# A change to a kernel

A Trainium2 kernel in raw Bass. Each change is traced through the code before it is run; then its result is given, and at the end why.

## The inputs

From the reference program:

~~~python
D_MODEL = 1024
BATCH = 1
SEQ = 256
DEPTH = 2
GRID_W = 64
CTX_LEN = 256
RMS_EPS = 1e-6
N_MOD = 9
FFN_HIDDEN = 2816
GM_GROUPS = 4
GM_WIDTH = 512
GM_CHUNK = 128
DN_HEADS = 4
DN_HEAD_DIM = 128
DN_WIDTH = DN_HEADS * DN_HEAD_DIM
DN_CONV = 5
DN_CHUNK = 64
MLA_HEADS = 8
MLA_NOPE = 64
MLA_ROPE = 32
MLA_QK = MLA_NOPE + MLA_ROPE
MLA_V = 64
MLA_WIDTH = MLA_HEADS * MLA_V
MLA_Q_LORA = 384
MLA_KV_LORA = 256
Q_BLOCK = 128
ROPE_BASE = 10000.0
N_BRANCH = 3
IN_SPLITS = (2 * GM_WIDTH, 3 * DN_WIDTH, DN_WIDTH, 4 * DN_HEADS, MLA_Q_LORA, MLA_KV_LORA + MLA_ROPE, N_BRANCH * D_MODEL)
IN_WIDTH = sum(IN_SPLITS)
kernel_name = 'hybrid_gmlp_deltanet_mla_prefix_dit'
_drawn_inputs = setup_inputs
def setup_inputs(seed: int = 0) -> dict:
    key = jax.random.key(seed)
    keys = iter(jax.random.split(key, 48))
    f32 = jnp.float32
    L, D = DEPTH, D_MODEL
    def nrm(shape, scale):
        return jax.random.normal(next(keys), shape, f32) * scale
    def gain(shape):
        return 1.0 + 0.05 * jax.random.normal(next(keys), shape, f32)
    dt = jnp.exp(jax.random.uniform(next(keys), (L, 2, DN_HEADS), f32, math.log(1e-3), math.log(1e-1)))
    a_log = jnp.log(jax.random.uniform(next(keys), (L, 2, DN_HEADS), f32, 1.0, 16.0))
    return {
        'x': nrm((BATCH, SEQ, D), 1.0),
        'c': nrm((BATCH, D), 1.0),
        'ctx': nrm((BATCH, CTX_LEN, D), 1.0),
        'c_ctx': nrm((D,), 1.0),
        'ada_w': nrm((L, D, N_MOD * D), D ** -0.5),
        'ada_b': nrm((L, N_MOD * D), 0.02),
        'ffn1_norm': gain((L, D)),
        'ffn1_w_gu': nrm((L, D, 2 * FFN_HIDDEN), D ** -0.5),
        'ffn1_w_down': nrm((L, FFN_HIDDEN, D), FFN_HIDDEN ** -0.5),
        'mix_norm': gain((L, D)),
        'w_in': nrm((L, D, IN_WIDTH), D ** -0.5),
        'gm_ln': gain((L, GM_WIDTH)),
        'gm_ws': nrm((L, GM_GROUPS, GM_CHUNK, GM_CHUNK), GM_CHUNK ** -0.5),
        'gm_bs': 1.0 + nrm((L, GM_GROUPS, GM_CHUNK), 0.1),
        'dn_conv': nrm((L, DN_CONV, 3 * DN_WIDTH), DN_CONV ** -0.5),
        'dn_a_log': a_log,
        'dn_dt_bias': jnp.log(jnp.expm1(dt)),
        'dn_out_norm': gain((L, DN_HEAD_DIM)),
        'mla_q_norm': gain((L, MLA_Q_LORA)),
        'mla_w_uq': nrm((L, MLA_Q_LORA, MLA_HEADS * MLA_QK), MLA_Q_LORA ** -0.5),
        'mla_kv_norm': gain((L, MLA_KV_LORA)),
        'mla_w_ukv': nrm((L, MLA_KV_LORA, MLA_HEADS * (MLA_NOPE + MLA_V)), MLA_KV_LORA ** -0.5),
        'mla_qk_norm_q': gain((L, MLA_QK)),
        'mla_qk_norm_k': gain((L, MLA_QK)),
        'w_branch_gm': nrm((L, GM_WIDTH, D), GM_WIDTH ** -0.5),
        'w_branch_dn': nrm((L, DN_WIDTH, D), DN_WIDTH ** -0.5),
        'w_branch_mla': nrm((L, MLA_WIDTH, D), MLA_WIDTH ** -0.5),
        'w_out': nrm((L, D, D), D ** -0.5),
        'ffn2_norm': gain((L, D)),
        'ffn2_w_gu': nrm((L, D, 2 * FFN_HIDDEN), D ** -0.5),
        'ffn2_w_down': nrm((L, FFN_HIDDEN, D), FFN_HIDDEN ** -0.5),
    }
def setup_inputs(seed=0):
    import zlib
    import numpy as np
    out = dict(_drawn_inputs(seed))
    spreads = {}
    factors = {'gm_ln': 3.185,
     'dn_out_norm': 3.54,
     'mla_q_norm': 8.0,
     'mla_kv_norm': 7.604,
     'mla_qk_norm_q': 8.0,
     'mla_qk_norm_k': 8.0}
    for name, (base, spread) in spreads.items():
        noise = np.random.default_rng([zlib.crc32(name.encode()), seed]).standard_normal(out[name].shape)
        drawn = base * np.exp(spread * noise) if base else spread * noise
        out[name] = jnp.asarray(drawn.astype(out[name].dtype))
    for name, factor in factors.items():
        out[name] = (out[name] * factor).astype(out[name].dtype)
    return out
~~~

## The kernel

This version passes the check below. Parts that the changes do not touch are left out, as marked.

~~~python
from contextlib import ExitStack
import numpy as np
import concourse.bass as bass
from concourse import mybir
F32 = mybir.dt.float32
F32R = mybir.dt.float32r
ACT = mybir.ActivationFunctionType
ALU = mybir.AluOpType
AX = mybir.AxisListType
P = 128
D = 1024
DC = D // P
SEQ = 256
CTX = 256
T = SEQ + CTX
DEPTH = 2
FFN = 2816
FC = FFN // P
# ... lines 19 to 21 left out
HEADS = 4
MH = 8
NOPE = 64
ROPE = 32
QK = NOPE + ROPE
# ... lines 27 to 31 left out
UNIT = 256
PANEL = 8 * UNIT
RING = 3
# ... lines 35 to 59 left out
    def put(name, a, rows=slice(0, P)):
# ... lines 61 to 80 left out
    half = ROPE // 2
# ... lines 82 to 94 left out
    def half(a):
        if pending:
            out.append(np.concatenate([pending.pop(), a.reshape(P, -1)], axis=1))
        else:
            pending.append(a.reshape(P, -1))
# ... lines 100 to 103 left out
        for part in parts:
# ... lines 105 to 113 left out
    def std(w, c0):
        chunk(w, c0)
        chunk(w, c0 + P)
# ... lines 117 to 120 left out
    def ffn(l, f, carry):
        gu, down = inp[f"ffn{f + 1}_w_gu"][l], inp[f"ffn{f + 1}_w_down"][l]
        a = ADA_FIRST
        for i in range(FC // 2):
            for main in (2 * i * P, FFN + 2 * i * P):
                std(gu, main)
                if carry is not None:
                    ada(carry, a)
                    a += 1
        for g in range(4):
            for s in range(3):
                std(down[s * D:(s + 1) * D], 2 * g * P)
                if carry is not None and (3 * g + s) % 2 == 0:
                    ada(carry, a)
                    a += 1
        assert carry is None or a == ADA_PANELS
# ... lines 137 to 149 left out
        last = np.zeros((D, UNIT), np.float32)
# ... lines 151 to 186 left out
        def put(name, a, rows=slice(0, P)):
# ... lines 188 to 206 left out
    both = [np.concatenate([inp["ada_b"][l], inp["ffn1_norm"][l], inp["mix_norm"][l], inp["ffn2_norm"][l]])
            for l in range(DEPTH)]
# ... lines 209 to 216 left out
    def ffn(l, f, carry):
        a = ADA_FIRST
        start[l, "gu", f] = len(out)
        for i in range(FC):
            out.append("split")
            if carry is not None:
                ada(carry, a)
                a += 1
        start[l, "down", f] = len(out)
        for q in range(12):
            out.append("split")
            if carry is not None and q % 2 == 0:
                ada(carry, a)
                a += 1
# ... lines 231 to 249 left out
KINDS, START, ADA_AT = panel_kinds()
# ... lines 251 to 254 left out
    def add(key, who):
        number[key] = len(owner)
        owner.append(who)
# ... lines 258 to 302 left out
def backbone(nc, wts, par_d, cst_d, mod_d, x_d, c_d, out_d):
    number, owner, counts = product_owners()
    split_before = np.cumsum([0] + [k == "split" for k in KINDS]).tolist()
    with ExitStack() as ctx:
        def sb(name, shape, dt=F32):
            return ctx.enter_context(nc.sbuf_tensor(name, shape, dt))
        def sem(name):
            return ctx.enter_context(nc.semaphore(name))
# ... lines 311 to 314 left out
        u_hi = sb("u_hi", [P, DC, T], F32R)
        u_lo = sb("u_lo", [P, DC, T], F32R)
        sq = sb("sq", [P, 4, T])
        rt = sb("rt", [P, 2, T])
        par = sb("par", [P, NPAR])
        cst = sb("cst", [P, NCST])
        cond = sb("cond", [P, DC, 2])
        cond32 = sb("cond32", [P, DC, 32])
        ada_turned = sb("ada_turned", [P, 256])
        mod_par = sb("mod_par", [P, DEPTH, 96])
# ... lines 325 to 330 stand in the diff
        def at(name, slot, n, dt=F32):
            return nc.alloc_sbuf_tensor_at(name, [P, n, T], dt, offset=base + slot * SLOT)
        h_hi = at("hidden_hi", 0, FC, F32R)
        h_lo = at("hidden_lo", FC, FC, F32R)
# ... lines 335 to 338 left out
        m_hi = at("m_hi", 0, DC, F32R)
        m_lo = at("m_lo", DC, DC, F32R)
# ... lines 341 to 368 left out
        S = view(16, 2)
# ... lines 370 to 407 left out
        eps = small[:, 228:229]
        out_eps, query_eps = small[:, 229:230], small[:, 230:231]
        key_norm, inverse = [small[:, a:a + 16].rearrange("p (t c) -> p t c", c=HEADS) for a in (240, 192)]
        out_root = small[:, 192:208].rearrange("p (c t) -> p c t", c=HEADS)
        bank = [ctx.enter_context(nc.psum_tensor(f"bank{i}", [P, 512], F32)) for i in range(8)]
        def C(name, rows=slice(0, P)):
# ... lines 414 to 418 left out
        ident, ones = C("ident"), C("ones")
# ... lines 420 to 434 left out
        u_rounded = sem("u_rounded")
# ... lines 436 to 441 left out
        y_rest_ready = sem("y_rest_ready")
        m_rounded = sem("m_rounded")
        cond_ready = sem("cond_ready")
        cond_zeroed = sem("cond_zeroed")
# ... lines 446 to 455 stand in the diff
        gmv_stats_ready = sem("gmv_stats_ready")
        gmv_root_ready = sem("gmv_root_ready")
        ya_ready = sem("ya_ready")
        borders_zeroed = sem("borders_zeroed")
# ... lines 460 to 518 left out
        m_rest_ready = sem("m_rest_ready")
# ... lines 520 to 526 left out
        class Steps:
            def __init__(self, eng, s):
                self.eng, self.s, self.n = eng, s, 0
            def __call__(self, ins):
                ins.then_inc(self.s, 1)
                self.n += 1
# ... lines 533 to 556 stand in the diff
        ROOTED = [0, 4 + 2 * 4]
        TURNED = [0, 2 * 4 + 2 * 4]
        def halves(nt):
            return [(0, slice(0, SEQ)), (1, slice(SEQ, T))][:nt // SEQ]
        def count_after(q, who):
            return counts[who][q + 1]
        def wait_drained(eng, key):
            q = number[key] if isinstance(key, tuple) else key
            eng.wait_ge(drained[owner[q]], count_after(q, owner[q]))
        def wait_product(eng, key):
            eng.wait_ge(product_made, number[key] + 1)
        def bank_of(key):
            return bank[number[key] % 4]
# ... lines 570 to 573 left out
        BEFORE, BEHIND = [LOW, HIGH], [HIGH, LOW]
# ... lines 575 to 581 left out
        class Splits:
# ... lines 583 to 593 left out
            def upto(self, n):
                while self.n < len(SPLITS) and SPLITS[self.n] < n:
                    self.next()
        @block.sync
        def _(sp):
# ... lines 599 to 615 left out
        def _(pool):
# ... lines 617 to 621 left out
            for l in range(DEPTH):
# ... lines 623 to 627 left out
                for j in range(4):
# ... lines 629 to 640 left out
                    for d in range(2):
                        rows = BEFORE[d]
# ... lines 643 to 648 left out
                        pool.tensor_tensor(beside[rows, :, :], beside[rows, :, :], factor,
                                           ALU.mult).then_inc(beside_ready[d], 1)
        @block.scalar
        def _(act):
            step = Steps(act, act_step)
            def round_panel(n, sb):
                for part in range(2):
                    b = 2 * sb + part
                    if part == 0:
                        act.wait_ge(panel_in[n % RING], 16 * (n // RING + 1))
                    if b >= HALVES:
# ... lines 660 to 697 stand in the diff
                h0 = FC * (2 * l + f)
                def pair(i):
                    def rounded(c):
                        act.wait_ge(drained["v"], v0 + 2 * i + c + 1)
                        act.activation(h_hi[:, 2 * i + c, 0:w], sg[:, c, 0:w], ACT.Copy).then_inc(hidden_rounded, 1)
                    def gate(c):
                        act.wait_ge(product_made, q0 + 1 + 4 * i + c)
                        if i:
                            act.wait_ge(hidden_ready, h0 + 2 * i + c - 1)
                        act.activation(sg[:, c, 0:w], bank[(q0 + c) % 4][:, 0:w], ACT.Silu).then_inc(drained["a"], 1)
                    splits.next()
                    gate(0)
                    gate(1)
                    splits.next()
                    rounded(0)
                    rounded(1)
                splits.upto(START[l, "gu", f] + 1)
                for i in range(FC // 2):
                    pair(i)
                splits.past((l, "down", f), 22)
            act.wait_ge(cond_in, 16)
            step(act.activation(cond[:, :, :], cond[:, :, :], ACT.Silu))
            step.wait()
# ... lines 721 to 726 left out
            for l in range(DEPTH):
                w = width(l)
                nt = w // P
# ... lines 730 to 738 stand in the diff
                    wait_product(act, (l, "gmu", c))
                    act.activation(ya[:, c, 0:w], bank_of((l, "gmu", c))[:, 0:w],
                                   ACT.Gelu_apprx_tanh).then_inc(drained["a"], 1)
                for p in range(2):
                    splits.upto(START[l, "gmv"] + p + 2)
                    for t in range(nt):
                        wait_product(act, (l, "gmv", p, t))
                        act.activation(gv[:, t, p * UNIT:(p + 1) * UNIT], bank_of((l, "gmv", p, t))[:, 0:UNIT],
                                       ACT.Gelu_apprx_tanh).then_inc(drained["a"], 1)
                act.wait_ge(gmv_stats_ready, l + 1)
                act.activation(lnr[:, 0:nt], mv[:, 0:nt, 1], ACT.Sqrt, bias=eps[:, :]).then_inc(gmv_root_ready, 1)
# ... lines 750 to 754 left out
                def latent_root(n, dst, tiles, size):
                    act.wait_ge(latent_summed, 2 * l + n + 1)
                    act.activation(dst[:, 0:tiles], bank[7][:, 4 * n:4 * n + tiles], ACT.Sqrt, bias=eps[:, :],
                                   scale=1.0 / size).then_inc(latent_rooted, 1)
# ... lines 759 to 773 left out
                def token_tile(key, n, scale, cols, dst):
# ... lines 775 to 777 left out
                    act.activation(sq[:, n % 4, 0:cols], bank_of(key)[:, 0:cols], ACT.Square,
                                   scale=scale).then_inc(tok_squared, 1)
# ... lines 780 to 948 left out
                for j in range(4):
# ... lines 950 to 966 left out
                    for d in range(2):
                        rows, cols = BEFORE[d], BEHIND[d]
# ... lines 969 to 987 left out
                act.activation(out_root[:, :, 0:nt], bank[4][:, 0:16].rearrange("p (c t) -> p c t", c=HEADS)[:, :, 0:nt], ACT.Sqrt,
                               bias=out_eps, scale=1.0 / P).then_inc(outs_rooted, 1)
# ... lines 990 to 992 left out
                for pair in range(DC // 2):
                    h0 = pair * 9
                    for b in range(3):
                        for c in range(2):
# ... lines 997 to 1001 left out
                            act.activation(sig[:, 2 * b + c, 0:w], bank_of(key)[:, 0:w],
                                           ACT.Sigmoid).then_inc(drained["a"], 1)
# ... lines 1004 to 1006 left out
                    for b in range(3):
                        splits.past((l, "merge"), h0 + 6 + b)
                    for c in range(2):
                        act.wait_ge(m_added, DC * l + 2 * pair + c + 1)
# ... lines 1011 to 1017 stand in the diff
            class Weights:
                def __init__(self):
                    self.n, self.part = 0, 0
                    self.release, self.left, self.following = None, None, None
# ... lines 1022 to 1042 left out
                def half(self, width=P):
                    if self.part == 0:
                        self.skip()
                    n, part = self.n, self.part
                    assert KINDS[n] == "split"
                    sb = split_before[n]
                    self.part = 1 - part
                    if part == 0:
                        pe.wait_ge(first_rest_ready, sb + 1)
                        self.left = self.release
                        self.release = None
                    else:
                        pe.wait_ge(panel_left[n % RING], n // RING + 1)
                        self.n += 1
                        self.left = None
                    self.following = None
                    b = 2 * sb + part
                    self.owed, self.unreported, self.count = self.unreported, 1, 0
                    return [x[:, b % HALVES, :].rearrange("p (k n) -> p k n", n=width) for x in (w_hi, w_lo)]
# ... lines 1062 to 1079 left out
            weights = Weights()
            def free_bank(key):
                q = number[key]
                if q >= 4:
                    wait_drained(pe, q - 4)
# ... lines 1085 to 1089 left out
            def split_matmul(out, lhs, rhs, start, stop):
                for n, (a, b) in enumerate(((0, 0), (1, 0), (0, 1))):
                    last = weights.used(pe.matmul(out, lhs[a], rhs[b], start=start and n == 0, stop=stop and n == 2))
                return last
# ... lines 1094 to 1109 left out
            def ada_sums(l, n):
# ... lines 1111 to 1113 left out
                conditions = ada_conditions(l, n)
                for s in range(conditions):
                    total = ada_home(l, n)[s].rearrange("p a (j n) -> p (a j) n", n=256)
                    for j in range(4):
# ... lines 1118 to 1131 stand in the diff
                    free_bank(key)
                    for k in range(DC):
                        if ready is not None:
                            pe.wait_ge(ready, base + k + 1)
                        last = split_matmul(bank_of(key)[:, 0:w], [x[:, k, :] for x in w2],
# ... lines 1137 to 1162 stand in the diff
                    pair(i)
                    if carry is not None and i % 2:
                        ada_sums(carry, 2 + i // 2)
                hid = (h_hi, h_lo)
                for g in range(4):
                    for s in range(3):
                        for c in range(2):
                            w2 = weights.half()
                            key = (l, "down", f, 2 * g + c)
                            if g == 0 and c == 0:
# ... lines 1173 to 1178 stand in the diff
                            if s == 2:
                                last.then_inc(product_made, 1)
                            if carry is not None and (g, s, c) in ((1, 0, 1), (3, 2, 0)):
                                ada_sums(carry, 7 if g == 1 else 8)
            pe.wait_ge(cond_ready, 1)
# ... lines 1184 to 1202 stand in the diff
                        w2 = weights.half(UNIT)
                        for t in range(nt):
                            key = (l, "gmv", p, t)
                            if part == 0:
# ... lines 1207 to 1211 left out
                            if part == 1:
                                last.then_inc(product_made, 1)
# ... lines 1214 to 1471 left out
                for i in range(HEADS):
                    pe.wait_ge(outs_squared, HEADS * l + i + 1)
                    for t in range(nt):
                        total = bank[4][:, 4 * i + t:4 * i + t + 1]
# ... lines 1476 to 1478 left out
                def spread_root(i):
# ... lines 1480 to 1482 left out
                    for t in range(nt):
                        last = pe.matmul(bank[5 + i % 2][:, t * P:(t + 1) * P], out_root[:, i, t:t + 1].to_broadcast([P, P]),
                                         ident, start=True, stop=True)
                    last.then_inc(outs_spread, 1)
                for gq in range(4):
# ... lines 1488 to 1495 left out
                    for b in range(3):
                        w2 = weights.half(UNIT)
                        if gq == 0:
                            pe.wait_ge(y_rest_ready, 3 * (l + 1))
                        for c in range(2):
                            key = (l, "branch", 2 * gq + c, b)
                            free_bank(key)
                            for k in range(4):
                                last = split_matmul(bank_of(key)[:, 0:w], [x[:, k, c * P:(c + 1) * P] for x in w2],
                                                    [x[b][:, k, 0:w] for x in (y_hi, y_lo)], k == 0, k == 3)
# ... lines 1506 to 1516 stand in the diff
            tt, ts, stt = dve.tensor_tensor, dve.tensor_scalar, dve.scalar_tensor_tensor
            ada_panels = iter([n for n, kind in enumerate(KINDS) if kind == "ada"] + [N_PANELS])
            ada_of = {at: key for key, at in ADA_AT.items()}
            next_ada = next(ada_panels)
            def ada_products(at):
# ... lines 1522 to 1526 left out
                dve.wait_ge(panel_in[at % RING], 16 * (at // RING + 1))
                panel = ring[:, at % RING * PANEL:(at % RING + 1) * PANEL].rearrange("p (k a t) -> p k a t", k=2, a=2)
                conditions = ada_conditions(l, n)
                made = [None, None]
# ... lines 1531 to 1533 left out
                for kk in range(2):
                    k = 2 * i + kk
                    for s in range(conditions):
                        total = ada_home(l, n)[s]
# ... lines 1538 to 1550 left out
                else:
                    last.then_inc(panel_left[at % RING], 1)
            def rest_of_panel(n, sb):
# ... lines 1554 to 1557 left out
                for part in range(2):
                    b = 2 * sb + part
                    dve.wait_ge(weights_rounded, b + 1)
                    tt(w_lo[:, b % HALVES, :], half_source(n % RING, part),
# ... lines 1562 to 1579 stand in the diff
                    last = tt(total, total, fresh, ALU.add)
                    if k < DC - 2:
# ... lines 1582 to 1616 stand in the diff
                    at = ADA_AT[l, UNIT_PANELS * n + UNIT_PANELS - 1]
                    dve.wait_ge(panel_left[at % RING], at // RING + 1)
                else:
                    dve.wait_ge(ada_summed, unit - 1)
                dve.transpose(ada_turned[:, :], bank[7 - unit % 2][:, 0:256]).then_inc(ada_read, 1)
                dve.wait_ge(ada_read, unit + 1)
                m = mods[:, l, n * DC:(n + 1) * DC, :]
                step(tt(m, ada_turned[:, :].rearrange("p (c s) -> p c s", s=32)[:, :, 0:2],
                        mod_par[:, l, n * DC:(n + 1) * DC].unsqueeze(2).to_broadcast([P, DC, 2]), ALU.add))
                step.wait()
                i, what = divmod(n, 3)
                if what == 1:
                    step(stt(scales[:, l, i, :, :], m, 1.0,
                             mod_par[:, l, 72 + i * DC:72 + (i + 1) * DC].unsqueeze(2).to_broadcast([P, DC, 2]),
                             ALU.add, ALU.mult))
                    step.wait()
                elif n in (2, 8):
# ... lines 1634 to 1648 stand in the diff
                h0 = FC * (2 * l + f)
                def pair(i):
                    def up(c):
                        dve.wait_ge(product_made, q0 + 4 * i + 3 + c)
                        dve.wait_ge(drained["a"], a0 + 2 * i + c + 1)
                        tt(sg[:, c, 0:w], sg[:, c, 0:w], bank[(q0 + 2 + c) % 4][:, 0:w],
                           ALU.mult).then_inc(drained["v"], 1)
                    def rest(c):
                        dve.wait_ge(hidden_rounded, h0 + 2 * i + c + 1)
                        tt(h_lo[:, 2 * i + c, 0:w], sg[:, c, 0:w], h_hi[:, 2 * i + c, 0:w].bitcast(F32),
                           ALU.subtract).then_inc(hidden_ready, 1)
# ... lines 1660 to 1663 left out
                    rest(1)
                splits.upto(START[l, "gu", f] + 1)
                for i in range(FC // 2):
# ... lines 1667 to 1679 stand in the diff
            def rope(dst, src, tmp, cos, sin):
                n = src.shape[1]
                def table(x):
# ... lines 1683 to 1687 left out
                if dst is src:
                    step.wait()
                step(tt(dst, src, table(cos), ALU.mult))
                step.wait()
                return tt(dst, dst, tmp, ALU.add)
# ... lines 1693 to 1708 stand in the diff
                for t in range(nt):
                    wait_drained(dve, (l, "gmv", 1, t))
                    step(dve.bn_stats(stats, gv[:, t, :]))
                    step.wait()
                    step(dve.bn_aggr(mv[:, t, :], stats))
                    step.wait()
# ... lines 1715 to 1717 left out
                step.wait()
# ... lines 1719 to 2007 left out
                for pair in range(DC // 2):
                    h0 = pair * 9
                    splits.past((l, "merge"), h0 + 5)
                    for b in range(3):
                        splits.past((l, "merge"), h0 + 6 + b)
                        for c in range(2):
# ... lines 2014 to 2019 left out
                            if b:
                                wait_drained(dve, key)
                                last = tt(m, m, mtmp[:, c, 0:w], ALU.add)
                                if b == 1:
                                    step(last)
                                    step.wait()
                                else:
                                    last.then_inc(m_added, 1)
                    for c in range(2):
                        j = 2 * pair + c
                        dve.wait_ge(m_rounded, DC * l + j + 1)
                        tt(m_lo[:, j, 0:w], macc[:, c, 0:w], m_hi[:, j, 0:w].bitcast(F32),
                           ALU.subtract).then_inc(m_rest_ready, 1)
                    if pair % 2 and l + 1 < DEPTH:
                        modulations(l + 1, pair // 2)
# ... lines 2035 to 2045 stand in the diff
    from concourse.bass_utils import run_bass_kernel_spmd
    inp = {k: np.asarray(v) for k, v in inputs.items()}
    arrays = {
# ... lines 2049 to 2061 left out
~~~

## The check

Each version is built for the chip and then run in the instruction-level simulator with its race detector on. The run must end, and the outputs must be finite and agree with the reference within bounds. A version can fail by a data race, a semaphore race, a deadlock, NaN or inf, wrong values, a read of memory that it has not written, or a refusal by the build. The simulator fills memory that was never written with NaN and refuses most reads of bytes that still belong to an earlier tile.

## Change 1, to the kernel above

~~~diff
--- before.py
+++ after.py
@@ -325,6 +325,7 @@
         mods = sb("mods", [P, DEPTH, 72, 2])
         scales = sb("scales", [P, DEPTH, 3, DC, 2])
         small = sb("small", [P, 256])
+        norm_roots = sb("norm_roots", [P, 8])
         SLOT = T * 4
         base = -(-nc.sbuf_base // 32) * 32
         sb("arena", [P, 48 * T])
@@ -446,10 +447,14 @@
         mods_ready = sem("mods_ready")
         product_made = sem("product_made")
         drained = {"a": sem("drained_by_act"), "v": sem("drained_by_dve")}
-        squares = sem("squares")
-        summed = sem("summed")
-        roots = sem("roots")
-        root_used = sem("root_used")
+        partial_ready = sem("partial_ready")
+        first_made = sem("first_made")
+        first_residual = sem("first_residual")
+        last_squared = sem("last_squared")
+        tokens_summed = sem("tokens_summed")
+        tokens_rooted = sem("tokens_rooted")
+        tokens_inverted = sem("tokens_inverted")
+        tokens_spread = sem("tokens_spread")
         chunk_scaled = sem("chunk_scaled")
         u_rest_ready = sem("u_rest_ready")
         gmv_normed = sem("gmv_normed")
@@ -533,24 +538,36 @@
                 return self.n
             def wait(self, n=None):
                 self.eng.wait_ge(self.s, self.n if n is None else n)
-        def unit_plan():
-            plan, n, m = {}, 0, 0
-            def add(key, k):
-                nonlocal n, m
-                plan[key] = (n, m, k)
-                n += 1
-                m += k
+        def norm_parts():
+            parts, first = {}, {}
+            n = 0
             for l in range(DEPTH):
-                add((l, "norm", 0), 2)
-                add((l, "norm", 1), 2)
-                add((l, "norm", 2), 2)
-            return plan
-        units = unit_plan()
+                for i in range(3):
+                    both = [(0, slice(0, SEQ)), (1, slice(SEQ, T))]
+                    if l + 1 == DEPTH and i == 2:
+                        parts[l, i] = [both[:1]]
+                    elif l == i == 0:
+                        parts[l, i] = [both]
+                    else:
+                        parts[l, i] = [both[:1], both[1:]]
+                    first[l, i] = n
+                    n += len(parts[l, i])
+            return parts, first
+        PARTS, PART_AT = norm_parts()
+        SUM, LAST, FRESH_SQUARE = 0, 1, 2
+        SECOND = bank[5]
+        def part_of(l, i, part):
+            cols = slice(PARTS[l, i][part][0][1].start, PARTS[l, i][part][-1][1].stop)
+            tiles = (cols.stop - cols.start) // P
+            return PART_AT[l, i] + part, cols, bank[4 + part], norm_roots[:, 4 * part:4 * part + tiles], tiles
+        def split_norms_before(l, i):
+            return sum(len(PARTS[key]) > 1 for key in PARTS if key < (l, i))
+        def norm_items(l, i):
+            return [(part, k) for part in range(len(PARTS[l, i])) for k in range(DC)]
         def ada_conditions(l, n):
             return 1 if l + 1 == DEPTH and n >= 5 else 2
         def ada_home(l, n):
             return ADA_SUMS["merge" if l and n < 2 else "ffn"]
-        units_width = {(l, "norm", i): T if i < 2 or l + 1 < DEPTH else SEQ for l in range(DEPTH) for i in range(3)}
         def width(l):
             return T if l + 1 < DEPTH else SEQ
         SQUARED = [0, 4 + 2 * 4]
@@ -660,38 +677,35 @@
                         act.wait_ge(half_used, b - HALVES + 1)
                     act.activation(w_hi[:, b % HALVES, :], half_source(n % RING, part), ACT.Copy).then_inc(weights_rounded, 1)
             splits = Splits(round_panel)
-            def square(key, k, src, rows=slice(0, P), w=T, buf=sq):
-                n, m, _ = units[key]
-                m += k
-                if m >= 4:
-                    act.wait_ge(summed, m - 3)
-                act.activation(buf[rows, m % 4, 0:w], src, ACT.Square).then_inc(squares, 1)
-            def root(key, size, w=T, rows=slice(0, P)):
-                n, m, k = units[key]
-                act.wait_ge(summed, m + k)
-                if n >= 2:
-                    act.wait_ge(root_used, n - 1)
-                act.activation(rt[rows, n % 2, 0:w], bank[4 + n % 2][rows, 0:w], ACT.Sqrt, bias=eps[rows, :],
-                               scale=1.0 / size).then_inc(roots, 1)
-            def norm(l, i, w, h_key):
-                n, m, _ = units[(l, "norm", i)]
-                if h_key is not None:
-                    wait_drained(act, h_key + (DC - 1,))
-                act.wait_ge(squares, m + 1)
-                square((l, "norm", i), 1, h[:, DC - 1, 0:w], w=w)
-                root((l, "norm", i), D, w)
+            def norm(l, i, h_key):
+                def square(part):
+                    q, cols, _, _, _ = part_of(l, i, part)
+                    if part + 1 < len(PARTS[l, i]):
+                        act.wait_ge(first_residual, split_norms_before(l, i) + 1)
+                    elif h_key is not None:
+                        wait_drained(act, h_key + (DC - 1,))
+                    act.wait_ge(tokens_summed, PART_AT[l, i])
+                    act.activation(sq[:, LAST, cols], h[:, DC - 1, cols], ACT.Square).then_inc(last_squared, 1)
+                def root(part):
+                    q, _, sums, roots, tiles = part_of(l, i, part)
+                    act.wait_ge(tokens_summed, q + 1)
+                    act.activation(roots, sums[:, 0:tiles], ACT.Sqrt, bias=eps[:, :], scale=1.0 / D).then_inc(tokens_rooted, 1)
+                act.activation(norm_roots[:, 7:8], eps, ACT.Sqrt)
+                square(0)
+                root(0)
                 act.wait_ge(mods_ready, UNITS * l + 3 * i + 2)
-                for k in range(DC):
-                    if k == 1 and l == i == 0:
+                for n, (part, k) in enumerate(norm_items(l, i)):
+                    if l == i == 0 and n == 1:
                         splits.upto(START[0, "gu", 0] + 1)
-                    if k < DC - 1:
-                        act.wait_ge(chunk_scaled, (3 * l + i) * (DC - 1) + k + 1)
-                    else:
-                        act.wait_ge(root_used, n + 1)
-                    for s, cols in halves(w):
+                    act.wait_ge(chunk_scaled, DC * PART_AT[l, i] + n + 1)
+                    for c, cols in PARTS[l, i][part]:
                         last = act.activation(u_hi[:, k, cols], sq[:, k % 4, cols], ACT.Identity,
-                                              bias=mods[:, l, 3 * i * DC + k, s:s + 1])
+                                              bias=mods[:, l, 3 * i * DC + k, c:c + 1])
                     last.then_inc(u_rounded, 1)
+                    if len(PARTS[l, i]) > 1 and n == 1:
+                        square(1)
+                    elif len(PARTS[l, i]) > 1 and n == 3:
+                        root(1)
             def ffn(l, f, w):
                 q0 = number[(l, "g", f, 0)]
                 v0 = counts["v"][q0]
@@ -730,9 +744,9 @@
                 if l:
                     wait_drained(act, (l - 1, "out", DC - 1))
                     act.dma_start(par[:, :], par_d[:, l * NPAR:(l + 1) * NPAR]).then_inc(par_in, 16)
-                norm(l, 0, T, (l - 1, "down", 1) if l else None)
+                norm(l, 0, (l - 1, "down", 1) if l else None)
                 ffn(l, 0, T)
-                norm(l, 1, T, (l, "down", 0))
+                norm(l, 1, (l, "down", 0))
                 for c in range(GMC):
                     if c % 2 == 0:
                         splits.upto(START[l, "gmu"] + c // 2 + 2)
@@ -1011,7 +1025,7 @@
                         act.activation(m_hi[:, 2 * pair + c, 0:w], macc[:, c, 0:w], ACT.Copy).then_inc(m_rounded, 1)
                 for p in range(4):
                     splits.upto(START[l, "out"] + p + 2)
-                norm(l, 2, w, (l, "out"))
+                norm(l, 2, (l, "out"))
                 ffn(l, 1, w)
         @block.tensor
         def _(pe):
@@ -1118,14 +1132,35 @@
                         last = pe.matmul(bank[7 - unit % 2][32 * j:32 * j + 32, 0:256], C("pick")[:, 32 * s:32 * s + 32],
                                          total[:, j, :], start=s == 0, stop=s == conditions - 1)
                 last.then_inc(ada_summed, 1)
-            def sums(key, w=T, buf=sq):
-                n, m, count = units[key]
-                if n >= 2:
-                    pe.wait_ge(roots, n - 1)
-                for k in range(count):
-                    pe.wait_ge(squares, m + k + 1)
-                    pe.matmul(bank[4 + n % 2][:, 0:w], ones, buf[:, (m + k) % 4, 0:w],
-                              start=k == 0, stop=k == count - 1).then_inc(summed, 1)
+            def sums(l, i, part):
+                q, cols, total, _, tiles = part_of(l, i, part)
+                pe.wait_ge(chunk_scaled, DC * PART_AT[l, i])
+                pe.wait_ge(partial_ready, 3 * l + i + 1)
+                pe.wait_ge(last_squared, q + 1)
+                for t in range(tiles):
+                    for slot in (SUM, LAST):
+                        last = pe.matmul(total[:, t:t + 1], sq[:, slot, cols.start + t * P:cols.start + (t + 1) * P], ones[:, 0:1],
+                                         start=slot == SUM, stop=slot == LAST)
+                last.then_inc(tokens_summed, 1)
+            def spread(l, i, part):
+                q, cols, out, roots, tiles = part_of(l, i, part)
+                pe.wait_ge(tokens_inverted, q + 1)
+                for t in range(tiles):
+                    last = pe.matmul(out[:, cols.start + t * P:cols.start + (t + 1) * P], roots[:, t:t + 1].to_broadcast([P, P]),
+                                     ident, start=True, stop=True)
+                last.then_inc(tokens_spread, 1)
+            def last_product(key, w2, src, chunks, norm_key):
+                l, i = norm_key
+                for part in range(2):
+                    cols = part_of(l, i, part)[1]
+                    out = SECOND if part else bank_of(key)
+                    for n, (k, kw, start) in enumerate(chunks):
+                        if part and n == len(chunks) // 2:
+                            sums(l, i, 0)
+                        last = split_matmul(out[:, cols], [x[:, kw, :] for x in w2], [x[:, k, cols] for x in src],
+                                            n == 0 if part else start, n == len(chunks) - 1)
+                    last.then_inc(product_made if part else first_made, 1)
+                spread(l, i, 0)
             def std(keys, w, src, ready, base):
                 for c, key in enumerate(keys):
                     w2 = weights.half()
@@ -1137,26 +1172,39 @@
                                             [x[:, k, 0:w] for x in src], k == 0, k == DC - 1)
                     ready = None
                     last.then_inc(product_made, 1)
-            def streamed(outs, w, src, ready, base):
+            def streamed(outs, parts, src, ready, base, between=None):
                 for c, w2 in enumerate(weights.both()):
                     outs[c] = (outs[c], w2)
-                for k in range(DC):
-                    pe.wait_ge(ready, base + k + 1)
-                    for out, w2 in outs:
-                        last = split_matmul(out, [x[:, k, :] for x in w2], [x[:, k, 0:w] for x in src], k == 0,
-                                            k == DC - 1)
-                        if k == DC - 1:
-                            last.then_inc(product_made, 1)
+                for part, cols in enumerate(parts):
+                    for k in range(DC):
+                        pe.wait_ge(ready, base + DC * part + k + 1)
+                        for out, w2 in outs:
+                            last = split_matmul(out[:, cols], [x[:, k, :] for x in w2], [x[:, k, cols] for x in src], k == 0,
+                                                k == DC - 1)
+                            if k == DC - 1 and part == len(parts) - 1:
+                                last.then_inc(product_made, 1)
+                        if between is not None and part == 0:
+                            between(k)
+            def normed(keys, l, i):
+                for key in keys:
+                    free_bank(key)
+                n = len(PARTS[l, i])
+                def second_part(k):
+                    if n > 1 and k == 1:
+                        sums(l, i, 1)
+                    elif n > 1 and k == 4:
+                        spread(l, i, 1)
+                streamed([bank_of(key) for key in keys], [part_of(l, i, part)[1] for part in range(n)], u, u_rest_ready,
+                         DC * PART_AT[l, i], second_part)
             u = (u_hi, u_lo)
-            def ffn(l, f, w, carry, ready_base):
+            def ffn(l, f, w, carry):
+                following = (l, 1) if f == 0 else (l + 1, 0) if l + 1 < DEPTH else None
                 h0 = FC * (2 * l + f)
                 def pair(i):
                     for part in range(2):
                         keys = [(l, "gu"[part], f, 2 * i + c) for c in range(2)]
                         if i == 0 and part == 0:
-                            for key in keys:
-                                free_bank(key)
-                            streamed([bank_of(key)[:, 0:w] for key in keys], w, u, u_rest_ready, ready_base)
+                            normed(keys, l, 2 * f)
                         else:
                             std(keys, w, u, None, 0)
                 for i in range(FC // 2):
@@ -1173,6 +1221,9 @@
                                 pe.wait_ge(hidden_ready, h0 + min(8 * s + 8, FC))
                             if s == 0:
                                 free_bank(key)
+                            if following is not None and (g, s, c) == (3, 2, 1):
+                                last_product(key, w2, hid, [(k, k - 8 * s, False) for k in range(8 * s, FC)], following)
+                                continue
                             for k in range(8 * s, min(8 * s + 8, FC)):
                                 last = split_matmul(bank_of(key)[:, 0:w], [x[:, k - 8 * s, :] for x in w2],
                                                     [x[:, k, 0:w] for x in hid], k == 0, k == FC - 1)
@@ -1184,19 +1235,16 @@
             for p in range(RING):
                 ada(0, p)
             pe.wait_ge(inputs_in, 16 * 2)
-            sums((0, "norm", 0))
+            sums(0, 0, 0)
             for p in range(RING, ADA_FIRST):
                 ada(0, p)
+                if p == RING:
+                    spread(0, 0, 0)
             for l in range(DEPTH):
                 w = width(l)
                 nt = w // P
-                if l:
-                    sums((l, "norm", 0))
-                ffn(l, 0, T, 0 if l == 0 else None, (3 * l) * DC)
-                sums((l, "norm", 1))
-                for c in range(2):
-                    free_bank((l, "gmu", c))
-                streamed([bank_of((l, "gmu", c))[:, 0:w] for c in range(2)], w, u, u_rest_ready, (3 * l + 1) * DC)
+                ffn(l, 0, T, 0 if l == 0 else None)
+                normed([(l, "gmu", 0), (l, "gmu", 1)], l, 1)
                 std([(l, "gmu", 2), (l, "gmu", 3)], w, u, None, 0)
                 for p in range(2):
                     for part in range(2):
@@ -1506,11 +1554,19 @@
                             last.then_inc(product_made, 1)
                 for c in range(2):
                     free_bank((l, "out", c))
-                streamed([bank_of((l, "out", c))[:, 0:w] for c in range(2)], w, (m_hi, m_lo), m_rest_ready, DC * l)
-                for p in range(1, 4):
+                streamed([bank_of((l, "out", c)) for c in range(2)], [slice(0, w)], (m_hi, m_lo), m_rest_ready, DC * l)
+                for p in range(1, 3):
                     std([(l, "out", 2 * p), (l, "out", 2 * p + 1)], w, (m_hi, m_lo), None, 0)
-                sums((l, "norm", 2), w)
-                ffn(l, 1, w, l + 1 if l + 1 < DEPTH else None, (3 * l + 2) * DC)
+                std([(l, "out", 6)], w, (m_hi, m_lo), None, 0)
+                if len(PARTS[l, 2]) > 1:
+                    w2 = weights.half()
+                    free_bank((l, "out", 7))
+                    last_product((l, "out", 7), w2, (m_hi, m_lo), [(k, k, k == 0) for k in range(DC)], (l, 2))
+                else:
+                    std([(l, "out", 7)], w, (m_hi, m_lo), None, 0)
+                    sums(l, 2, 0)
+                    spread(l, 2, 0)
+                ffn(l, 1, w, l + 1 if l + 1 < DEPTH else None)
         @block.vector
         def _(dve):
             step = Steps(dve, dve_step)
@@ -1562,18 +1618,11 @@
                        w_hi[:, b % HALVES, :].bitcast(F32), ALU.subtract).then_inc(
                            panel_left[n % RING] if part else first_rest_ready, 1)
             splits = Splits(rest_of_panel)
-            def reciprocal_root(key, w=T, rows=slice(0, P)):
-                n = units[key][0]
-                r = rt[rows, n % 2, 0:w]
-                dve.wait_ge(roots, n + 1)
-                step(dve.reciprocal(r, r))
-                step.wait()
-                return r
-            def square_sum(key, k, w):
-                n, m, _ = units[key]
-                total, fresh = sq[:, m % 4, 0:w], sq[:, (m + 2) % 4, 0:w]
-                if k == 0 and m:
-                    dve.wait_ge(summed, m)
+            def square_sum(l, i, k):
+                w = PARTS[l, i][-1][-1][1].stop
+                total, fresh = sq[:, SUM, 0:w], sq[:, FRESH_SQUARE, 0:w]
+                if k == 0:
+                    dve.wait_ge(tokens_summed, PART_AT[l, i])
                 step(tt(total if k == 0 else fresh, h[:, k, 0:w], h[:, k, 0:w], ALU.mult))
                 step.wait()
                 if k:
@@ -1582,35 +1631,48 @@
                         step(last)
                         step.wait()
                     else:
-                        last.then_inc(squares, 1)
-            def norm(l, i, w):
-                n = units[(l, "norm", i)][0]
-                r = reciprocal_root((l, "norm", i), w)
+                        last.then_inc(partial_ready, 1)
+            def norm(l, i, second_residual=None):
+                base = DC * PART_AT[l, i]
+                items = norm_items(l, i)
+                def inverse(part):
+                    q, _, _, roots, _ = part_of(l, i, part)
+                    dve.wait_ge(tokens_rooted, q + 1)
+                    dve.reciprocal(roots, roots).then_inc(tokens_inverted, 1)
+                def scaled(n):
+                    part, k = items[n]
+                    q, _, r, _, _ = part_of(l, i, part)
+                    if k == 0:
+                        dve.wait_ge(tokens_spread, q + 1)
+                    elif k >= 4:
+                        dve.wait_ge(u_rest_ready, base + n - 3)
+                    for c, cols in PARTS[l, i][part]:
+                        last = stt(sq[:, k % 4, cols], h[:, k, cols], scales[:, l, i, k, c:c + 1], r[:, cols], ALU.mult, ALU.mult)
+                    last.then_inc(chunk_scaled, 1)
+                def rest(n):
+                    part, k = items[n]
+                    dve.wait_ge(chunk_scaled, base + n + 1)
+                    dve.wait_ge(u_rounded, base + n + 1)
+                    for c, cols in PARTS[l, i][part]:
+                        last = stt(u_lo[:, k, cols], sq[:, k % 4, cols], mods[:, l, 3 * i * DC + k, c:c + 1],
+                                   u_hi[:, k, cols].bitcast(F32), ALU.add, ALU.subtract)
+                    last.then_inc(u_rest_ready, 1)
+                inverse(0)
                 if l == i == 0:
                     modulations(0, 0)
                     modulations(0, 1)
-                def rest(k):
-                    dve.wait_ge(u_rounded, (3 * l + i) * DC + k + 1)
-                    for s, cols in halves(w):
-                        last = stt(u_lo[:, k, cols], sq[:, k % 4, cols], mods[:, l, 3 * i * DC + k, s:s + 1],
-                                   u_hi[:, k, cols].bitcast(F32), ALU.add, ALU.subtract)
-                    last.then_inc(u_rest_ready, 1)
-                for k in range(DC + 1):
-                    if 4 <= k < DC:
-                        dve.wait_ge(u_rest_ready, (3 * l + i) * DC + k - 3)
-                    if k < DC:
-                        for s, cols in halves(w):
-                            last = stt(sq[:, k % 4, cols], h[:, k, cols], scales[:, l, i, k, s:s + 1], r[:, cols],
-                                       ALU.mult, ALU.mult)
-                        last.then_inc(chunk_scaled if k < DC - 1 else root_used, 1)
-                    if k >= 1:
-                        if k < DC:
-                            dve.wait_ge(chunk_scaled, (3 * l + i) * (DC - 1) + k)
-                        else:
-                            dve.wait_ge(root_used, n + 1)
-                        rest(k - 1)
-                    if k == 1 and l == i == 0:
-                        splits.upto(START[0, "gu", 0] + 1)
+                for n in range(len(items) + 1):
+                    if n < len(items):
+                        scaled(n)
+                    if n:
+                        rest(n - 1)
+                    if n == 1:
+                        if l == i == 0:
+                            splits.upto(START[0, "gu", 0] + 1)
+                        if second_residual is not None:
+                            second_residual()
+                    elif n == 3 and len(PARTS[l, i]) > 1:
+                        inverse(1)
             def modulations(l, n):
                 unit = UNITS * l + n
                 if unit < 2:
@@ -1634,15 +1696,28 @@
                     step(ts(m, m, 0.5, None, ALU.mult))
                     step.wait()
                 dve.sem_inc(mods_ready, 1)
-            def residual(key, l, i, j, w, norm_key):
+            def residual(key, l, i, j, w, following):
+                def add(parts, made):
+                    for s, cols in parts:
+                        last = stt(h[:, j, cols], made[:, cols], mods[:, l, (3 * i + 2) * DC + j, s:s + 1],
+                                   h[:, j, cols], ALU.mult, ALU.add)
+                    return last
+                def second():
+                    step.wait()
+                    wait_product(dve, key)
+                    add(PARTS[following][1], SECOND).then_inc(drained["v"], 1)
+                if following is not None and len(PARTS[following]) > 1 and j == DC - 1:
+                    dve.wait_ge(first_made, split_norms_before(*following) + 1)
+                    add(PARTS[following][0], bank_of(key)).then_inc(first_residual, 1)
+                    if key[1] == "down":
+                        step(add(PARTS[following][1], bank_of(key)))
+                    return second
                 wait_product(dve, key)
-                for s, cols in halves(w):
-                    last = stt(h[:, j, cols], bank_of(key)[:, cols], mods[:, l, (3 * i + 2) * DC + j, s:s + 1],
-                               h[:, j, cols], ALU.mult, ALU.add)
-                last.then_inc(drained["v"], 1)
-                if norm_key is not None and j < DC - 1:
+                add(halves(w), bank_of(key)).then_inc(drained["v"], 1)
+                if following is not None and j < DC - 1:
                     wait_drained(dve, key)
-                    square_sum(norm_key, j, units_width[norm_key])
+                    square_sum(*following, j)
+                return None
             def ffn(l, f, w, carry):
                 q0 = number[(l, "g", f, 0)]
                 a0 = counts["a"][q0]
@@ -1667,13 +1742,14 @@
                     pair(i)
                     if carry is not None and i % 2:
                         modulations(carry, 2 + i // 2)
-                following = (l, "norm", 1) if f == 0 else (l + 1, "norm", 0) if l + 1 < DEPTH else None
+                following = (l, 1) if f == 0 else (l + 1, 0) if l + 1 < DEPTH else None
                 for j in range(DC):
                     g, c = divmod(j, 2)
                     splits.past((l, "down", f), 6 * g + 4 + c)
                     if carry is not None and j == 2:
                         modulations(carry, 7)
-                    residual((l, "down", f, j), l, 0 if f == 0 else 2, j, w, following)
+                    second = residual((l, "down", f, j), l, 0 if f == 0 else 2, j, w, following)
+                return second
             def paired(ap):
                 pairs = ap.rearrange("p h (b e m) -> p h b e m", b=2, e=2)
                 return [pairs[:, :, :, e, :] for e in (1, 0)], [pairs[:, :, :, e, :] for e in (0, 1)]
@@ -1693,16 +1769,19 @@
             for k in range(DC - 1):
                 if k % 4 == 0:
                     dve.wait_ge(x_in[k // 4], 16 * 4)
-                square_sum((0, "norm", 0), k, T)
+                square_sum(0, 0, k)
             dve.wait_ge(inputs_in, 16 * 2)
+            second = None
             for l in range(DEPTH):
                 w = width(l)
                 nt = w // P
-                norm(l, 0, T)
-                ffn(l, 0, T, 0 if l == 0 else None)
+                norm(l, 0, second)
+                if l:
+                    modulations(l, 8)
+                second = ffn(l, 0, T, 0 if l == 0 else None)
+                norm(l, 1, second)
                 if l == 0:
                     modulations(0, 8)
-                norm(l, 1, T)
                 for n in range(START[l, "gmu"], START[l, "low"]):
                     splits.upto(n + 2)
                 dve.wait_ge(par_in, 16 * (l + 1))
@@ -2035,11 +2114,9 @@
                 for j in range(DC):
                     if j % 2 == 0:
                         splits.upto(START[l, "out"] + j // 2 + 2)
-                    residual((l, "out", j), l, 1, j, w, (l, "norm", 2))
-                norm(l, 2, w)
-                ffn(l, 1, w, l + 1 if l + 1 < DEPTH else None)
-                if l + 1 < DEPTH:
-                    modulations(l + 1, 8)
+                    second = residual((l, "out", j), l, 1, j, w, (l, 2))
+                norm(l, 2, second)
+                second = ffn(l, 1, w, l + 1 if l + 1 < DEPTH else None)
 _NAMES = ("wts", "par", "cst", "mod", "x", "c")
 def kernel(**inputs):
     import concourse.bacc as bacc
~~~

### Trace

1. Hunks, in order.
- 325: adds SBUF `norm_roots` [P, 8].
- 446: four norm semaphores replaced by eight.
- 533: `PARTS` and `PART_AT` split norms into token halves; `sq` slots 0, 1, 2 named; `SECOND = bank[5]`; `part_of` gives `bank[4 + part]`.
- 660: ACT `norm` with `square`, `root` and a dummy Sqrt into `norm_roots[:, 7:8]`.
- 730, 1011: call sites.
- 1118: PE `sums`, `spread`, `last_product` (banks 4, 5, `bank_of(key)`).
- 1137: `streamed` by parts, `normed`.
- 1173, 1184, 1506: `last_product` calls for "down" 7 and "out" 7; first `spread`.
- 1562, 1582: DVE `square_sum`, `norm` reading the spread roots from PSUM.
- 1634: `residual` with a deferred `second`.
- 1667, 1693, 2035: `second` passed on; `modulations(., 8)` moved behind a norm.

2. Counts. Part numbers for (0,0), (0,1), (0,2), (1,0), (1,1), (1,2) are 1, 2, 2, 2, 2, 1, so `PART_AT` is 0, 1, 3, 5, 7, 9. `chunk_scaled`, `u_rounded` and `u_rest_ready` rise once per item: bases 0, 8, 24, 40, 56, 72, equal to `DC * PART_AT`. `partial_ready` rises once per norm and `3 * l + i + 1` runs 1 to 6. `split_norms_before + 1` is 1, 2, 3, 4 for the four split norms, matching `first_made` and `first_residual`. `product_made` and `drained["v"]` still rise once per key, with `second()` ahead of the next product's drain. No wait overshoots.

3. Cycle in norm (0,1)? PE: part 0, `first_made` 1; `sums(0,1,0)` needs `partial_ready` 2 (DVE j=6, earlier) and `last_squared` 2 (ACT, after `first_residual` 1, which needs only `first_made`). `spread` needs DVE `inverse(0)`, reached with no wait on the second part. `normed` first calls `free_bank` for gmu 0, 1: q−4 is down 4, 5. At k=0 it needs `u_rest_ready` 9, at k=1 10; DVE gives `rest(0)`, `second()`, `scaled(2)`, `rest(1)`. ACT `square(1)` at n=1 needs `second()`, already issued. `inverse(1)` at n=3 needs `root(1)` at ACT n=3, which needs `chunk_scaled` 12 (`scaled(3)`, issued just before) and `sums(0,1,1)` at k=1. `spread(0,1,1)` at k=4 needs `rest(4)` and `inverse(1)`; `scaled(8)` comes later. The chain has no loop. `Weights.both` and the `half_used` release are partly left out.

4. Accumulation in `last_product`, "down": `bank_of(key)` holds s=0,1 partials over 512 columns with bits set; part 0 adds with `start=False` on 0:256. Part 1 starts fresh in bank 5, columns 256:512, over chunks 16 to 21. DVE adds gate × the bank's 256:512 partial, then gate × `SECOND`; the residual is linear, so the sum is right. `step.wait()` orders the two updates of `h[:, 7, 256:512]`. For "out", part 1 is whole in `SECOND`, and the extra add is skipped. The interleaved `sums` uses bank 4, so its start flags leave bank 5's bits alone.

5. Start flags in `streamed` part 1: `k == 0` clears the bank's bits, not data, as the Trainium skill's "PSUM — Partial Sum Buffer" states; part 0's columns are complete and are not accumulated again. In `sums`, each column's group finishes before the next begins. Values survive.

6. Bank 4. `sums(.,0)` writes columns 0:4 for (0,0) and 0:2 for the other norms after `chunk_scaled >= base`, which covers the previous norm's reads. `root(0)` reads after `tokens_summed`; `spread` writes after `tokens_inverted`, behind that read; `scaled` waits `tokens_spread`. PE touches bank 4 no further in the norm.

7. Bank 5. Does `sums(.,1)` overwrite `SECOND` while DVE reads it? It waits `last_squared >= q + 1`, from `square(1)`, which waits `wait_drained(act, h_key + (7,))`, the increment on `second()`'s add. Closed. The `SECOND` write for down(0,0) follows reads of nothing in bank 5; for down(0,1) the last readers are norm (0,2)'s `scaled`, covered by PE's `u_rest_ready` waits in `normed`. For "out", bank 5 was read after `spread_root`; PE waits `y_rest_ready` before the branches, and the readers are left out.

8. `sq` slots. In split norms `square(1)` writes `sq[:, 1, 256:512]` while `scaled` uses 0:256: disjoint. `scaled(8)` and `(9)` overwrite slots 0, 1 at 256:512 after `tokens_spread`, which follows `sums(.,1)`. `scaled(10)` overwrites slot 2 there, last read by the `partial_ready` add, ordered through PE. For k ≥ 4, `u_rest_ready >= base + n − 3` is `rest(n−4)`: n=12 waits `rest(8)`. Earlier `sq` readers before `square_sum` at k=0 are reached through the products, since PE waited for all `u_rest_ready`, and before the "out" products for all `m_rest_ready`.

9. The dummy `act.activation(norm_roots[:, 7:8], eps, ACT.Sqrt)` is first in `norm` and carries no wait. `eps` is read here before any semaphore of the norm; its writer is left out, and ACT's prologue lines 721 to 726 likewise. Column 7 belongs to no root slice: (0,0) uses 0:4, split parts 0:2 and 4:6. It is never read. Six writes hit the same bytes with no increment on any of them, all on ACT. The same skill page lists the ScalarE queue as strict FIFO, and each later dummy lies behind waits (`chunk_scaled`, `tokens_summed`) that were raised in response to ACT instructions issued after the earlier dummy. The write-after-write is separated by a whole norm.

10. `norm_roots` reuse. `root(0)` of (0,1) writes 0:2, last read by `spread(0,0,0)`; `tokens_summed` 2 comes from a later matmul, and matmuls complete in order. `reciprocal` follows `tokens_rooted`. The broadcast stationary operand is a `[P, 1]` SBUF float32 column against `ident`, output 128 float32 columns in one bank: legal. `scaled` has one PSUM tensor input, the limit.

11. Moved modulations. `mods_ready` order stays 0 to 8, then 9 onward: `modulations(0, 8)` runs after norm (0,1), before layer 1's unit 0 in the merge; `modulations(1, 8)` runs after norm (1,0). ACT's waits `UNITS * l + 3 * i + 2` are 2, 5, 8 plus the layer base and never need unit 8. Is bank 7 (unit 8) or bank 6 (unit 17) rewritten first? The gmu products use banks 0 to 3; DVE's transpose precedes `gmv_stats_ready` and the first ffn pair. Unit 8's gate is read in ffn 1, later. PE's `ada_read` waits are left out.

12. `h[:, 7]` reads: `square(0)` waits `first_residual`; `scaled(7)` follows `tokens_spread`, downstream of it. `scaled(15)` is downstream of `drained["v"]`. For (1,2), the unsplit path uses `wait_drained` on out 7. For (0,0), `h_key` is None and the input wait for chunk 7 is left out.

13. No printed line gives a certain fault. Possible ones, in order: the unguarded `eps` read and repeated write of the dummy Sqrt, then the early `SECOND` write. The riskiest new access is `sums(l, i, 1)` into bank 5, closed by `pe.wait_ge(last_squared, q + 1)` behind `wait_drained`. The version is expected to pass.

Verdict before the run: it passes the check (chance of passing: 62 in 100).

### Result

The version passed the check. It also gave the right result on a Trainium2 chip.

## Why change 1 passed

A near version failed with a data race:

~~~text
PsumBankConflict: PSUM bank conflict (core 0): DVE READ(bank3) and the earlier PE WRITE(bank3) both use PSUM bank 3, partitions 0-31, and nothing orders them: the earlier instruction is PE instruction #1725 and engine DVE is only synchronized with PE instructions through #1716.
Prior Instruction I-6040 :  PE Matmult out=[dt.float32@bank3_set+256:[[512, 128], [1, 256]]] in=[dt.float32r@hidden_lo_50_set+9472:[[11264, 128], [1, 256]], dt.float32r@w_hi_set+1280:[[3072, 128], [1, 128]]] start_tensor_calc=False stop_tensor_calc=False tile_size=(128, 128) tile_position=(0, 0) 
[cut]
~~~

From that version to this one (the hunks that bear on the fault; 2 others are left out):

~~~diff
--- before.py
+++ after.py
@@ -556,4 +556,5 @@
         PARTS, PART_AT = norm_parts()
         SUM, LAST, FRESH_SQUARE = 0, 1, 2
+        SECOND = bank[5]
         def part_of(l, i, part):
             cols = slice(PARTS[l, i][part][0][1].start, PARTS[l, i][part][-1][1].stop)
@@ -1151,12 +1152,12 @@
             def last_product(key, w2, src, chunks, norm_key):
                 l, i = norm_key
-                start_inside = any(start for _, _, start, _ in chunks)
                 for part in range(2):
                     cols = part_of(l, i, part)[1]
-                    for n, (k, kw, start, stop) in enumerate(chunks):
+                    out = SECOND if part else bank_of(key)
+                    for n, (k, kw, start) in enumerate(chunks):
                         if part and n == len(chunks) // 2:
                             sums(l, i, 0)
-                        last = split_matmul(bank_of(key)[:, cols], [x[:, kw, :] for x in w2], [x[:, k, cols] for x in src],
-                                            start, stop and (part or start_inside))
+                        last = split_matmul(out[:, cols], [x[:, kw, :] for x in w2], [x[:, k, cols] for x in src],
+                                            n == 0 if part else start, n == len(chunks) - 1)
                     last.then_inc(product_made if part else first_made, 1)
                 spread(l, i, 0)
@@ -1697,18 +1698,21 @@
                 dve.sem_inc(mods_ready, 1)
             def residual(key, l, i, j, w, following):
-                def add(parts):
+                def add(parts, made):
                     for s, cols in parts:
-                        last = stt(h[:, j, cols], bank_of(key)[:, cols], mods[:, l, (3 * i + 2) * DC + j, s:s + 1],
+                        last = stt(h[:, j, cols], made[:, cols], mods[:, l, (3 * i + 2) * DC + j, s:s + 1],
                                    h[:, j, cols], ALU.mult, ALU.add)
                     return last
                 def second():
+                    step.wait()
                     wait_product(dve, key)
-                    add(PARTS[following][1]).then_inc(drained["v"], 1)
+                    add(PARTS[following][1], SECOND).then_inc(drained["v"], 1)
                 if following is not None and len(PARTS[following]) > 1 and j == DC - 1:
                     dve.wait_ge(first_made, split_norms_before(*following) + 1)
-                    add(PARTS[following][0]).then_inc(first_residual, 1)
+                    add(PARTS[following][0], bank_of(key)).then_inc(first_residual, 1)
+                    if key[1] == "down":
+                        step(add(PARTS[following][1], bank_of(key)))
                     return second
                 wait_product(dve, key)
-                add(halves(w)).then_inc(drained["v"], 1)
+                add(halves(w), bank_of(key)).then_inc(drained["v"], 1)
                 if following is not None and j < DC - 1:
                     wait_drained(dve, key)
~~~

The fragile place is the last product before a split norm. DVE starts its residual on `bank_of(key)` after only `dve.wait_ge(first_made, ...)`, while PE is still running part 1 of `last_product`. The rule comes from the Trainium skill, "PSUM — Partial Sum Buffer": two engines on one bank × quadrant collide even at disjoint columns. The message enforces the same rule.

The near version wrote part 1 with `split_matmul(bank_of(key)[:, cols], ...)`. The message's prior instruction I-6040 is a matmul into `bank3_set+256`, 256 columns wide, reading `hidden_lo`. That matches part 1 of the "down" 7 product. The DVE read is not printed, but the counts identify it. Offset 9472 is 18 × 512 + 256, chunk 18, and `hidden_lo` is read by the third matmul of `split_matmul`, so #1725 is the ninth matmul of part 1 and #1716 is the last of part 0, which raises `first_made`. The read behind that wait is `add(PARTS[following][0])` on columns 0:256.

Here `out = SECOND if part else bank_of(key)` moves part 1 to bank 5, so `first_made` follows the last PE write to the key's bank. The next write there goes through `free_bank`, which waits for `drained["v"]` from `second()`. For "down", the s=0,1 partial left in columns 256:512 is added by `step(add(PARTS[following][1], bank_of(key)))`, and `step.wait()` orders it before the `SECOND` add. Bank 5 is reused only after `pe.wait_ge(last_squared, q + 1)`.

In the kernel before the change, `wait_product(dve, key)` came after the whole product, so the overlap did not exist.

The trace in hindsight. Steps 4 and 7 decided it: part 1 goes to bank 5, the two partial sums add linearly, and reuse of bank 5 waits on `last_squared`. The counts recompute (`PART_AT` 0, 1, 3, 5, 7, 9; bases 0 to 72). Step 4 stated the placement but never asked whether DVE's read after `first_made` shares a bank with PE's part 1, the hazard that `SECOND` removes.

Steps 3, 7, 9, 11 and 12 rested on left-out lines: `Weights.both`, bank 5's readers after `spread_root`, the `eps` writer, PE's `ada_read` waits, the chunk 7 input. The pass settles these for the checker, including the unwaited dummy Sqrt.

To carry over. When a matmul product is split by columns so that another engine can start on the first part, check that the later part writes a different PSUM bank, or that the read and the later part's writes are ordered, whichever of the two waits for the other; where nothing orders them, disjoint columns of one bank still conflict.
